# A change to a kernel

A Trainium2 kernel in Tile. Each change is traced through the code before it is run; then its result is given, and at the end why.

## The inputs

From the reference program:

~~~python
D_MODEL = 1024
BATCH = 1
SEQ = 256
DEPTH = 2
SGU_CHUNK = 128
SGU_GROUPS = 4
SGU_WIDTH = 512
SGU_GROUP_W = SGU_WIDTH // SGU_GROUPS
SSM_WIDTH = 512
SSM_GROUP = 16
SSM_GROUPS = SSM_WIDTH // SSM_GROUP
SSM_STATE = 64
DT_MIN = 0.001
DT_MAX = 0.1
ATT_HEADS = 8
HEAD_DIM = 64
ATT_WIDTH = ATT_HEADS * HEAD_DIM
MOBA_BLOCK = 256
MOBA_TOPK = 3
Q_CHUNK = 128
N_BRANCH = 3
IN_COLS = 2 * SGU_WIDTH + SSM_WIDTH + 3 * ATT_WIDTH + N_BRANCH * D_MODEL
D_FF = -(-8 * D_MODEL // (3 * 256)) * 256
DN_ALPHA = (2 * DEPTH) ** 0.25
DN_BETA = (8 * DEPTH) ** -0.25
LN_EPS = 1e-5
NEG_INF = -1e30
kernel_name = "gated_hybrid_gmlp_s5_moba_deepnorm"
~~~

The reference program's inputs, by name, type and shape:

~~~text
x: float32 [1, 256, 1024]
w_in: float32 [2, 1024, 6144]
sgu_ln_g: float32 [2, 512]
sgu_ln_b: float32 [2, 512]
sgu_w: float32 [2, 4, 128, 128]
sgu_b: float32 [2, 4, 128]
ssm_lambda_re: float32 [2, 32, 64]
ssm_lambda_im: float32 [2, 32, 64]
ssm_log_dt: float32 [2, 32]
ssm_b_re: float32 [2, 32, 64, 16]
ssm_b_im: float32 [2, 32, 64, 16]
ssm_c_re: float32 [2, 32, 16, 64]
ssm_c_im: float32 [2, 32, 16, 64]
ssm_d: float32 [2, 512]
glu_w: float32 [2, 512, 512]
glu_b: float32 [2, 512]
w_branch_a: float32 [2, 512, 1024]
w_branch_b: float32 [2, 512, 1024]
w_branch_c: float32 [2, 512, 1024]
w_out: float32 [2, 1024, 1024]
ln1_g: float32 [2, 1024]
ln1_b: float32 [2, 1024]
ffn_w1: float32 [2, 1024, 2816]
ffn_w3: float32 [2, 1024, 2816]
ffn_w2: float32 [2, 2816, 1024]
ln2_g: float32 [2, 1024]
ln2_b: float32 [2, 1024]
~~~

## The kernel

This version passes the check below. Parts that the changes do not touch are left out, as marked.

~~~python
import math
from contextlib import ExitStack
import concourse.bass as bass
import concourse.tile as tile
from concourse import mybir
from concourse._compat import with_exitstack
from concourse.masks import make_identity
F32 = mybir.dt.float32
F32R = mybir.dt.float32r
I32 = mybir.dt.int32
AF = mybir.ActivationFunctionType
OP = mybir.AluOpType
AX = mybir.AxisListType
P = 128
D = 1024
S = 256
DEPTH = 2
KD = D // P
FFT = 22
ALPHA = (2 * DEPTH) ** 0.25
EPS = 1e-5
GC = 0.044715
GS = math.sqrt(2.0 / math.pi)
BIG = 2.56e32
RAW, NSP, LOOK = 4, 6, 4
SSM_AT, SSM_STEP = (12.5, 8.5), (2.35, 2.6)
ATT_AT, ATT_STEP = 16.5, 2.3
W2_STEP = (3, 2, 2, 2, 2, 2, 2, 2, 1)
def on_pool(i):
    l, i = divmod(i, NPC)
    if l == 0 and i < 9:
        return i % 2 == 0 and i >= 2
    return i in ON_POOL
ON_POOL = (0, 1, 2, 3, 72, 73, 74, 75)
def piece_plan():
    plan = []
    plan += [("in_as", 2560, q) for q in range(4)]
    plan += [("in_ws", 1024 + P * m, 0) for m in range(4)]
    plan += [("in_ws", 2048 + P * m, 0) for m in range(4)]
    plan += [("in_ws", 1536 + P * m, 0) for m in range(4)]
    plan += [("in_as", 512, q) for q in range(4)]
    plan += [("in_ws", P * m, 0) for m in range(4)]
    for b in (0, 2):
        for c in range(2):
            plan += [("in_as", 3072 + b * D + 512 * c, q) for q in range(4)]
            plan += [("br" + "abc"[b], 512 * c, q) for q in range(2)]
    plan += [("in_as", 3072 + D + 512 * c, q) for c in range(2) for q in range(4)]
    plan += [("glu", m, 0) for m in range(2)]
    plan += [("brb", 512 * c, q) for c in range(2) for q in range(2)]
    plan += [("out", 512 * c, q) for c in range(2) for q in range(4)]
    plan += [("w1as", 0, q) for q in range(4)] + [("w3as", 0, q) for q in range(4)]
    done = 0
    for i in range(9):
        m = 4 + 2 * i
        plan += [("w1", m, 0), ("w1", m + 1, 0), ("w3", m, 0), ("w3", m + 1, 0)]
        plan += [("w2", kk, 0) for kk in range(done, done + W2_STEP[i])]
        done += W2_STEP[i]
    plan += [("w2", kk, 0) for kk in range(done, FFT)]
    return plan
PLAN = piece_plan()
NPC = len(PLAN)
class Weights:
    def __init__(self, nc, pool, wts):
        self.nc, self.pool, self.wts = nc, pool, wts
        self.n = DEPTH * NPC
        self.raw, self.split = {}, {}
        self.nr = self.ns = self.at = self.fin = 0
    def load(self, upto):
        while self.nr < min(upto, self.n):
            t = self.pool.tile([P, 1024], F32, tag="raw", name=f"raw{self.nr}", bufs=RAW)
            self.nc.sync.dma_start(t, self.wts[self.nr])
            self.raw[self.nr] = t
            self.nr += 1
    def advance(self):
        nc = self.nc
        while self.ns < min(self.at + LOOK, self.fin + NSP, self.n):
            i = self.ns
            self.load(i + 1)
            t = self.raw.pop(i)
            hi = self.pool.tile([P, 1024], F32R, tag="whi", name=f"whi{i}", bufs=NSP)
            lo = self.pool.tile([P, 1024], F32R, tag="wlo", name=f"wlo{i}", bufs=NSP)
            nc.scalar.activation(hi, t, AF.Copy)
            eng = nc.gpsimd if on_pool(i) else nc.vector
            eng.tensor_tensor(lo, t, hi.bitcast(F32), OP.subtract)
            self.split[i] = (hi, lo)
            self.ns += 1
            self.load(i + 1 + RAW)
    def get(self, what):
        assert PLAN[self.at % NPC][0] == what, (PLAN[self.at % NPC], what)
        self.at += 1
        self.advance()
        return self.split.pop(self.at - 1)
    def finish(self):
        self.fin += 1
        self.advance()
class Flow:
    def __init__(self):
        self.pos, self.n, self.events = 0.0, 0, []
    def at(self, t, f):
        self.events.append((t, self.n, f))
        self.n += 1
    def after(self, d, f):
        self.at(self.pos + d, f)
    def tick(self, d=0.5):
        self.pos += d
        while True:
            due = [e for e in self.events if e[0] <= self.pos + 1e-9]
            if not due:
                return
            e = min(due, key=lambda e: e[:2])
            self.events.remove(e)
            e[2]()
@with_exitstack
def tile_hybrid_trunk(ctx: ExitStack, tc: tile.TileContext, x, xt, wts, prm, sbc, sgw, sgb, lng, sgl, out):
    nc = tc.nc
    V, A, G, T_ = nc.vector, nc.scalar, nc.gpsimd, nc.tensor
    cp = ctx.enter_context(tc.tile_pool(name="cp", bufs=1))
    wp = ctx.enter_context(tc.tile_pool(name="wp", bufs=1))
    sp = ctx.enter_context(tc.tile_pool(name="sp", bufs=1))
    psum = ctx.enter_context(tc.tile_pool(name="psum", bufs=1, space=bass.MemoryType.PSUM))
    ctx.enter_context(tc.manual_schedule())
    def work(tag, shape=(P, 512), name=None, bufs=2):
        return sp.tile(list(shape), F32, tag=tag, name=name or tag, bufs=bufs)
    turn = {}
    def bank(group, name):
        n = turn.get(group, 0)
        turn[group] = n + 1
        return psum.tile([P, 512], F32, tag=f"b{group[n % len(group)]}", name=name)
    MAIN, PV, BU, SC, PY, PT, TR = (0, 1, 2), (3,), (4,), (5,), (6,), (7,), (4, 5)
    ACC, FF, TRF = (0, 1, 2, 3), (4, 5, 6, 7), (6, 7)
    W = Weights(nc, wp, wts)
    fl = Flow()
    tick, after = fl.tick, fl.after
    prs = cp.tile([P, 56 * DEPTH], F32, name="prs")
    xT = cp.tile([P, 2, KD, S], F32R, name="xT")
    xres = [cp.tile([P, D], F32, name=f"xres{t}") for t in range(2)]
    ident = cp.tile([P, P], F32, name="ident")
    dist = cp.tile([P, 384], F32, name="dist")
    mhalf = cp.tile([P, 1], F32, name="mhalf")
    cpad = cp.tile([P, 2, 16, 32], F32, name="cpad")
    xtmp = [wp.tile([P, 1024], F32, tag="raw", name=f"xt{i}", bufs=RAW) for i in range(2)]
    nc.sync.dma_start(xtmp[0], xt[0])
    W.load(1)
    nc.sync.dma_start(prs, prm)
    nc.sync.dma_start(xtmp[1], xt[1])
    W.load(2)
    def split_x(src, t, k0, n=4):
        hi = xT[:, 0, k0:k0 + n, t * P:(t + 1) * P]
        A.activation(hi, src, AF.Copy)
        V.tensor_tensor(xT[:, 1, k0:k0 + n, t * P:(t + 1) * P], src, hi.bitcast(F32), OP.subtract)
    def x_first(t):
        for h in range(2):
            split_x(xtmp[t].rearrange("p (k s) -> p k s", k=8)[:, 4 * h:4 * h + 4, :], t, 4 * h)
    x_first(0)
    W.at = -2
    W.advance()
    x_first(1)
    W.at = 0
    for t in range(2):
        nc.sync.dma_start(xres[t], x[t])
    make_identity(nc, ident)
    G.iota(dist[:, 0:128], pattern=[[-1, 128]], base=0, channel_multiplier=1, allow_small_or_imprecise_dtypes=True)
    G.iota(dist[:, 128:384], pattern=[[-1, 256]], base=128, channel_multiplier=1, allow_small_or_imprecise_dtypes=True)
    G.affine_select(dist[:, 0:128], dist[:, 0:128], pattern=[[-1, 128]], compare_op=OP.is_ge, fill=BIG,
                    base=0, channel_multiplier=1)
    G.affine_select(dist[:, 128:384], dist[:, 128:384], pattern=[[-1, 256]], compare_op=OP.is_ge, fill=BIG,
                    base=128, channel_multiplier=1)
    G.memset(mhalf, -0.5)
    G.memset(cpad, 0.0)
    NS = DEPTH * 16
    par = {n: cp.tile([P, NS], F32, name="par_" + n) for n in ("r", "c", "s", "cr", "ci")}
    d_half = cp.tile([P, 4 * DEPTH], F32, name="d_half")
    gb_half = cp.tile([P, 4 * DEPTH], F32, name="gb_half")
    ops = []
    def ssm_params():
        lre, lim, ldt = prs[:, 0:NS], prs[:, NS:2 * NS], prs[:, 2 * NS:3 * NS]
        scr = work("gq", name="scr", bufs=3)
        free = [scr[:, NS * i:NS * i + NS] for i in range(512 // NS)]
        def ts(o, i, s1, op0, s2=None, op1=None):
            if s2 is None:
                ops.append(lambda: V.tensor_scalar(o, i, s1, None, op0))
            else:
                ops.append(lambda: V.tensor_scalar(o, i, s1, s2, op0, op1))
        def tt(*a):
            ops.append(lambda: V.tensor_tensor(*a))
        def stt(*a):
            ops.append(lambda: V.scalar_tensor_tensor(*a))
# ... lines 188 to 190 left out
        def horner(o, z, cs):
            ts(o, z, cs[0], OP.mult)
            for c in cs[1:]:
                stt(o, o, c, z, OP.add, OP.mult)
        def exp_parts(z):
            ts(ta, z, 89.0, OP.min, -104.0, OP.max)
            ts(tb, ta, 1.0 / math.log(2.0), OP.mult, magic, OP.add)
            ts(tb, tb, magic, OP.subtract)
            stt(ta, tb, -0.693359375, ta, OP.mult, OP.add)
            stt(ta, tb, 2.12194440e-4, ta, OP.mult, OP.add)
            horner(em, ta, [1.0 / math.factorial(k) for k in range(8, 0, -1)])
            ts(tb, tb, 128.0, OP.min, -127.0, OP.max)
            ts(ti, tb, 127.0, OP.add, 8388608.0, OP.mult)
            return ti.bitcast(F32)
# ... lines 205 to 244 left out
    def run_ops(n):
        for f in ops[:n]:
            f()
        del ops[:n]
    def mm(o, l, r, start, stop):
        T_.matmul(o, l, r, start=start, stop=stop, skip_group_check=True)
    def mm3(o, wh, wl, ah, al, start, stop, w_moves):
        prods = ((wh, ah), (wh, al), (wl, ah))
        for n, (w, a) in enumerate(prods):
            l, r = (a, w) if w_moves else (w, a)
            mm(o, l, r, start and n == 0, stop and n == 2)
    def act_stationary(what, lhs, ktiles, evac, order="kt", mid=None, group=None, name="pa"):
        npc = ktiles // 2
        outs = [None, None]
        pcs = []
        def go(q, t):
            if q == 0:
                outs[t] = bank(group or MAIN, f"{name}{t}")
            h, l = pcs[q]
            for kk in range(2):
                k = 2 * q + kk
                mm3(outs[t], h[:, 512 * kk:512 * kk + 512], l[:, 512 * kk:512 * kk + 512],
                    lhs(0, k, t), lhs(1, k, t), k == 0, k == ktiles - 1, True)
            if q == npc - 1:
                after(1.0, lambda: evac(t, outs[t]))
        if order == "kt":
            for q in range(npc):
                pcs.append(W.get(what))
                go(q, 0)
                tick()
                go(q, 1)
                W.finish()
                tick()
        else:
            for q in range(npc):
                pcs.append(W.get(what))
                if q == npc - 1 and mid:
                    mid()
                go(q, 0)
                tick()
            for q in range(npc):
                go(q, 1)
                W.finish()
                tick()
    def x_lhs(part, k, t):
        return xT[:, part, k, t * P:(t + 1) * P]
    def w_stationary(what, o):
        h, l = W.get(what)
        for k in range(KD):
            mm3(o, h[:, P * k:P * k + P], l[:, P * k:P * k + P], xT[:, 0, k, :], xT[:, 1, k, :],
                k == 0, k == KD - 1, False)
            if k == 3:
                tick()
        W.finish()
        tick()
    def ws_pair(what, name, group=None):
        b = bank(group or MAIN, name).rearrange("p (m s) -> p m s", m=2)
        for m in range(2):
            w_stationary(what, b[:, m, :])
        return b
    def gelu2(o, src, half=False, then=None, d=0.5):
        shp = list(src.shape)
        q = work("gq", name="gq", bufs=3)[:, :math.prod(shp[1:])]
        if len(shp) == 3:
            q = q.rearrange("p (a b) -> p a b", a=shp[1])
        A.activation(q, src, AF.Square, scale=math.sqrt(GC * (4 if half else 1)))
        def f1():
            V.scalar_tensor_tensor(q, q, 1.0, src, OP.add, OP.mult)
            A.activation(q, q, AF.Tanh, scale=GS * (2 if half else 1))
            after(d, f2)
        def f2():
            V.scalar_tensor_tensor(o, q, 1.0, src, OP.add, OP.mult)
            if then:
                after(d, then)
        after(d, f1)
    def rstd_of(st, eps):
        mv = sp.tile([P, 2], F32, tag="mv", name="mv", bufs=2)
        V.bn_aggr(mv, st)
        ve = sp.tile([P, 1], F32, tag="ve", name="ve", bufs=2)
        G.tensor_scalar(ve, mv[:, 1:2], eps, None, OP.add)
        rs = sp.tile([P, 1], F32, tag="rs", name="rs", bufs=2)
        G.tensor_tensor(rs, ve, mhalf, OP.pow)
        return mv[:, 0:1], rs
    lns = {}
    def ln_half(t, h, ps):
        c = slice(512 * h, 512 * h + 512)
        if h == 0:
            lns[t] = sp.tile([P, 2, 6], F32, tag="bst", name="bst", bufs=2)
        V.scalar_tensor_tensor(xres[t][:, c], xres[t][:, c], ALPHA, ps, OP.mult, OP.add)
        V.bn_stats(lns[t][:, h, :], xres[t][:, c])
    def ln_fin(t, gb, last):
        y = xres[t]
        mu, rs = rstd_of(lns.pop(t), EPS)
        for h in range(2):
            c = slice(512 * h, 512 * h + 512)
            V.scalar_tensor_tensor(y[:, c], y[:, c], mu, gb[0][:, c], OP.subtract, OP.mult)
            V.scalar_tensor_tensor(y[:, c], y[:, c], rs, gb[1][:, c], OP.mult, OP.add)
            if last:
                nc.sync.dma_start(out[t * P:(t + 1) * P, c], y[:, c])
    def tr4(src, group, name):
        b = bank(group, name).rearrange("p (k s) -> p k s", k=4)
        for k in range(4):
            T_.transpose(b[:, k, :], src[:, P * k:P * k + P], ident)
        return b
    def x_transpose(t, h, group):
        b = tr4(xres[t][:, 512 * h:512 * h + 512], group, "xtp")
        split_x(b, t, 4 * h)
    def split(hi, lo, src, scale=None):
        if scale is None:
            A.activation(hi, src, AF.Copy)
            V.tensor_tensor(lo, src, hi.bitcast(F32), OP.subtract)
        else:
            A.activation(hi, src, AF.Copy, scale=scale)
            V.scalar_tensor_tensor(lo, src, scale, hi.bitcast(F32), OP.mult, OP.subtract)
    def bcast(dst, src, n):
        nc.sync.dma_start(dst, bass.AP(tensor=src.tensor, offset=src.offset, ap=[[0, P], [1, n]]))
    def br_tiles(name):
        return [sp.tile([P, 4, S], F32R, tag="br" + s, name=name + s, bufs=2) for s in "hl"]
    def ssm_load(l):
        bst = work("tg", name="bst", bufs=4).rearrange("p (c i h) -> p c i h", c=2, i=16)
        nc.sync.dma_start(bst.rearrange("p c i h -> p (c i h)"), sbc[l, 0])
        cst = work("tg", name="cst", bufs=4).rearrange("p (c i h) -> p c i h", c=2, i=16)
        nc.sync.dma_start(cst.rearrange("p c i h -> p (c i h)"), sbc[l, 1])
        return bst, cst
    def ssm_bbar(l, bst, cst):
        bb = sp.tile([P, 2, 16, 32], F32, tag="qT", name="bb")
        G.memset(bb, 0.0)
        bq = work("gq", (P, 2, 16, 16), name="bq", bufs=3)
        lc = slice(16 * l, 16 * l + 16)
        bc = {n: par[n][:, lc].unsqueeze(2).to_broadcast([P, 16, 16]) for n in ("cr", "ci")}
        for c in range(2):
            G.tensor_tensor(bq[:, 0], bst[:, 0], bc["cr" if c == 0 else "ci"], OP.mult)
            G.tensor_tensor(bq[:, 1], bst[:, 1], bc["ci" if c == 0 else "cr"], OP.mult)
            for q in range(2):
                pr = slice(64 * q, 64 * q + 64)
                G.tensor_tensor(bb[pr, c, :, 16 * q:16 * q + 16], bq[pr, 0], bq[pr, 1],
                                OP.subtract if c == 0 else OP.add)
        for c in range(2):
            for q in range(2):
                G.tensor_scalar(cpad[64 * q:64 * q + 64, c, :, 16 * q:16 * q + 16], cst[64 * q:64 * q + 64, c],
                                0.5 if c == 0 else -0.5, None, OP.mult)
        return bb
    def b_transpose(bb, group):
        bt = [cp.tile([P, 2, 4, P], F32R, tag="bt" + s, name="bt" + s) for s in "hl"]
        for c in range(2):
            b = tr4(bb[:, c].rearrange("p i h -> p (i h)"), group, "btp")
            split(bt[0][:, c], bt[1][:, c], b)
        return bt
    def table_ops(l, tab, tm, E, i0, n):
        todo = []
        jj = slice(i0, i0 + n)
# ... lines 396 to 398 left out
        def step(m, ii, w):
            cm = tab[:, ii, 0:1, m - 1:m].to_broadcast([P, w, 2, m])
            sm = tab[:, ii, 1:2, m - 1:m].to_broadcast([P, w, 2, m])
            nw = tab[:, ii, :, m:2 * m]
            u = tm[:, :w * 2 * m].rearrange("p (i c t) -> p i c t", i=w, c=2)
            E.tensor_tensor(u, tab[:, ii, :, 0:m], sm, OP.mult)
            E.tensor_tensor(nw, tab[:, ii, :, 0:m], cm, OP.mult)
            E.tensor_tensor(nw[:, :, 0], nw[:, :, 0], u[:, :, 1], OP.subtract)
            E.tensor_tensor(nw[:, :, 1], nw[:, :, 1], u[:, :, 0], OP.add)
        m = 1
        while m < P:
            w = min(n, 256 // m)
            for i in range(i0, i0 + n, w):
                todo.append(lambda m=m, i=i, w=w: step(m, slice(i, i + w), w))
            m *= 2
        return todo
    tab = cp.tile([P, 16, 2, P], F32, name="tab")
    prep = {}
    bst0 = ssm_load(0)
    tm0 = [work("gq", name=f"tm{i}", bufs=3) for i in range(2)]
    for i in range(14):
        fl.at(0.5 * i, lambda: run_ops(6))
    def prep0():
        prep["bb"] = ssm_bbar(0, *bst0)
        for f in table_ops(0, tab, tm0[1], G, 8, 8):
            f()
        dv = table_ops(0, tab, tm0[0], V, 0, 8)
        for n in range(0, len(dv), 2):
            after(0.5 + 0.25 * n, lambda n=n: [f() for f in dv[n:n + 2]])
    fl.at(7.0, prep0)
    fl.at(10.0, lambda: prep.update(bt=b_transpose(prep["bb"], TR)))
    late = None
    for l in range(DEPTH):
        turn.clear()
        base = float(l * NPC)
        fl.pos = base
        def at(t, f):
            fl.at(base + t, f)
        sg_g = work("tg", name="sg_g", bufs=4)
        sg_b = work("tg", name="sg_b", bufs=4)
        bcast(sg_g, sgl[l, 0], 512)
        bcast(sg_b, sgl[l, 1], 512)
        wtr = sp.tile([P, 4, P], F32, tag="wtr", name="wtr")
        nc.sync.dma_start(wtr, sgw[l])
        at(2, lambda: G.affine_select(wtr, wtr, pattern=[[0, 4], [1, P]], compare_op=OP.is_ge, fill=0.0,
                                      base=0, channel_multiplier=-1))
        sgbt = sp.tile([P, 4, P], F32, tag="sgbt", name="sgbt")
        bcast(sgbt.rearrange("p g t -> p (g t)"), sgb[l], 512)
        vt = [sp.tile([P, 512], F32, tag=f"vt{t}", name=f"vt{t}") for t in range(2)]
        act_stationary("in_as", x_lhs, KD, lambda t, b: A.activation(vt[t], b, AF.Copy), order="tk", mid=late)
        uT = [sp.tile([P, 4, S], F32R, tag="uT" + s, name="uT" + s) for s in "hl"]
        for m2 in range(2):
            b = ws_pair("in_ws", "pu")
            mc = slice(2 * m2, 2 * m2 + 2)
            after(0.5, lambda b=b, mc=mc: split(uT[0][:, mc, :], uT[1][:, mc, :], b))
        zt = []
        zf = sp.tile([P, 4, S], F32, tag="zf", name="zf")
        ss = {}
        def ssm_bu(i):
            j, r = divmod(i, 4)
            rr = slice(32 * r, 32 * r + 32)
            bt = prep["bt"]
            b = bank(BU, "pbu")
            for c in range(2):
                mm3(b[:, c * S:c * S + S], bt[0][rr, c, j, :], bt[1][rr, c, j, :], uT[0][rr, j, :], uT[1][rr, j, :],
                    True, True, False)
            ss[i] = b.rearrange("p (c h s) -> p c h s", c=2, h=2)
        def cs_of(i):
            return [tab[:, i, c, :].unsqueeze(1).unsqueeze(1).to_broadcast([P, 2, 2, P]) for c in range(2)]
        def ssm_demod(i):
            b, cs = ss[i], cs_of(i)
            a1 = work("sa", (P, 2, 2, P))
            a2 = work("sb", (P, 2, 2, P))
            v = work("sv", (P, 2, 2, P), bufs=1)
            V.tensor_tensor(a1, b, cs[0], OP.mult)
            V.tensor_tensor(a2, b, cs[1], OP.mult)
            G.tensor_tensor(v[:, 0], a1[:, 0], a2[:, 1], OP.add)
            G.tensor_tensor(v[:, 1], a1[:, 1], a2[:, 0], OP.subtract)
            ss[i] = v
        def ssm_scan(i):
            v = ss[i]
            g = work("sg", (P, 2, 2, P), bufs=1)
            rb = par["r"][:, 16 * l + i:16 * l + i + 1].to_broadcast([P, P])
            for c in range(2):
                V.tensor_tensor_scan(g[:, c, 0], rb, v[:, c, 0], 0.0, OP.mult, OP.add)
            ini = sp.tile([P, 2, 2], F32, tag="ini", name="ini", bufs=2)
            e = g[:, :, 0, P - 1]
            V.tensor_scalar(ini[:, 0], e, tab[:, i, 1, P - 1:P], None, OP.mult)
            V.scalar_tensor_tensor(ini[:, 1, 0:1], e[:, 0:1], tab[:, i, 0, P - 1:P], ini[:, 0, 1:2], OP.mult, OP.subtract)
            V.scalar_tensor_tensor(ini[:, 1, 1:2], e[:, 1:2], tab[:, i, 0, P - 1:P], ini[:, 0, 0:1], OP.mult, OP.add)
            for c in range(2):
                V.tensor_tensor_scan(g[:, c, 1], rb, v[:, c, 1], ini[:, 1, c:c + 1], OP.mult, OP.add)
            ss[i] = g
        def ssm_mod(i):
            g, cs = ss[i], cs_of(i)
            a1 = work("sa", (P, 2, 2, P))
            a2 = work("sb", (P, 2, 2, P))
            h = work("sh", (P, 2, 2, P))
            V.tensor_tensor(a1, g, cs[0], OP.mult)
            V.tensor_tensor(a2, g, cs[1], OP.mult)
            G.tensor_tensor(h[:, 0], a1[:, 0], a2[:, 1], OP.subtract)
            G.tensor_tensor(h[:, 1], a1[:, 1], a2[:, 0], OP.add)
            ss[i] = h
        ys = {}
        def ssm_y(i):
            j, r = divmod(i, 4)
            h = ss.pop(i)
            if r == 0:
                ys[j] = bank(PY, "py")
            o = ys[j][32 * r:32 * r + 32, 0:S]
            for c in range(2):
                T_.matmul(o, cpad[:, c, i, :], h[:, c].rearrange("p h s -> p (h s)"), start=c == 0, stop=c == 1,
                          skip_group_check=True, tile_position=(0, 32 * r))
            if r == 3:
                after(0.5, lambda: ssm_z(j))
        def ssm_z(j):
            xh = work("gx", (P, S), bufs=1)
            dd = d_half[:, 4 * l + j:4 * l + j + 1]
            V.scalar_tensor_tensor(xh, uT[0][:, j, :].bitcast(F32), dd, ys[j][:, 0:S], OP.mult, OP.add)
            V.scalar_tensor_tensor(xh, uT[1][:, j, :].bitcast(F32), dd, xh, OP.mult, OP.add)
            gelu2(zf[:, j, :], xh, half=True, then=lambda: fl.at(max(fl.pos, base + 37 + j), lambda: z_split(j)))
        def z_split(j):
            if not zt:
                zt.extend(br_tiles("z"))
            split(zt[0][:, j, :], zt[1][:, j, :], zf[:, j, :])
        for i in range(16):
            t0 = SSM_AT[l] + SSM_STEP[l] * i
            at(t0, lambda i=i: ssm_bu(i))
            at(t0 + 1, lambda i=i: ssm_demod(i))
            at(t0 + 2, lambda i=i: ssm_scan(i))
            at(t0 + 2.5, lambda i=i: ssm_mod(i))
            at(t0 + 4, lambda i=i: ssm_y(i))
        kT = sp.tile([P, 4, S], F32, tag="kT", name="kT")
        qT = None
        for n, sc in enumerate((1.0, 0.125)):
            if n == 1:
                qT = sp.tile([P, 4, S], F32, tag="qT", name="qT")
            for m2 in range(2):
                b = ws_pair("in_ws", "pkq")
                dst = (kT, qT)[n][:, 2 * m2:2 * m2 + 2, :]
# ... lines 539 to 541 left out
        def att_s(h):
            m, o = divmod(h, 2)
            rr = slice(64 * o, 64 * o + 64)
            b = bank(SC, "pss")
            T_.matmul(b[:, 0:128], qT[rr, m, 0:P], kT[rr, m, 0:P], start=True, stop=True, skip_group_check=True)
            T_.matmul(b[:, 128:384], qT[rr, m, P:S], kT[rr, m, :], start=True, stop=True, skip_group_check=True)
            at_s[h] = b
        def att_max(h):
            sc = work("as", (P, 384))
            V.scalar_tensor_tensor(sc, dist, -(2.0 ** -(h + 1)), at_s[h][:, 0:384], OP.mult, OP.add)
            st = sp.tile([P, 3, 2], F32, tag="ast", name="ast", bufs=3)
            seg = [sc[:, 0:128], sc[:, 128:384]]
            for i in range(2):
                V.tensor_reduce(st[:, 0, i:i + 1], seg[i], AX.X, OP.max, negate=True)
            for i in range(2):
                A.activation(seg[i], seg[i], AF.Exp, bias=st[:, 0, i:i + 1], accum_out=st[:, 1, i:i + 1])
            at_s[h] = sc, st, seg
        def att_norm(h):
            sc, st, seg = at_s[h]
            V.reciprocal(st[:, 2], st[:, 1])
            for i in range(2):
                G.tensor_scalar(seg[i], seg[i], st[:, 2, i:i + 1], None, OP.mult)
        def att_t(h):
            sc = at_s.pop(h)[0]
            b = bank(PT, "ppt")
            for i in range(3):
                T_.transpose(b[:, P * i:P * i + P], sc[:, P * i:P * i + P], ident)
            pt = work("at", (P, 384), bufs=1)
            A.activation(pt, b[:, 0:384], AF.Copy)
            at_s[h] = pt
        def att_v(h):
            m, o = divmod(h, 2)
            pt = at_s.pop(h)
            if o == 0:
                at_o[m] = bank(PV, "ppv")
            po = at_o[m][64 * o:64 * o + 64]
            hc = slice(64 * h, 64 * h + 64)
            tp = (0, 64 * o)
            T_.matmul(po[:, 0:256], vt[0][:, hc], pt[:, 0:256], start=True, stop=False, skip_group_check=True,
                      tile_position=tp)
            T_.matmul(po[:, 128:256], vt[1][:, hc], pt[:, 256:384], start=False, stop=True, skip_group_check=True,
                      tile_position=tp)
            if o == 1:
                if not brc:
                    brc.extend(br_tiles("brc"))
                after(0.5, lambda: split(brc[0][:, m, :], brc[1][:, m, :], at_o[m][:, 0:S]))
        for h in range(8):
# ... lines 589 to 592 left out
            at(t0 + 3, lambda h=h: att_t(h))
            at(t0 + 4, lambda h=h: att_v(h))
        vv = sp.tile([P, 2, 512], F32, tag="mrg", name="vv", bufs=2)
        def sg_ln(t):
            y = vv[:, t, :]
            st = sp.tile([P, 2, 6], F32, tag="bst", name="bst", bufs=2)
            V.bn_stats(st[:, 0, :], y)
            mu, rs = rstd_of(st[:, 0:1, :], 4 * EPS)
            V.scalar_tensor_tensor(y, y, mu, sg_g, OP.subtract, OP.mult)
            after(0.5, lambda: V.scalar_tensor_tensor(y, y, rs, sg_b, OP.mult, OP.add))
        act_stationary("in_as", x_lhs, KD, lambda t, b: gelu2(vv[:, t, :], b, then=lambda: sg_ln(t)))
        uu = sp.tile([P, 4, S], F32, tag="mrg", name="uu", bufs=2)
        for m2 in range(2):
            b = ws_pair("in_ws", "psu")
            after(0.5, lambda b=b, m2=m2: gelu2(uu[:, 2 * m2:2 * m2 + 2, :], b))
        bra = br_tiles("bra")
        def sgu_mix(t, d):
            b = bank(PT, "pmx").rearrange("p (g t) -> p g t", g=4)
            for g in range(4):
                T_.matmul(b[:, g, :], vv[:, t, P * g:P * g + P], wtr[:, g, :], start=True, stop=True,
                          skip_group_check=True)
            def f():
                tm = work("gq", (P, 4, P), name="sgm", bufs=3)
                V.tensor_tensor(tm, b, sgbt, OP.add)
                tcs = slice(t * P, t * P + P)
                V.scalar_tensor_tensor(tm, uu[:, :, tcs], 0.5, tm, OP.mult, OP.mult)
                split(bra[0][:, :, tcs], bra[1][:, :, tcs], tm)
            after(d, f)
        at(24.5, lambda: sgu_mix(0, 1.5))
        at(26.5, lambda: sgu_mix(1, 0.5))
        merged = []
        def gates(c):
            tg = [None, None]
            def evac(t, b):
                tg[t] = work("tg", name=f"tg{t}", bufs=4)
                A.activation(tg[t], b, AF.Tanh, scale=0.5)
            act_stationary("in_as", x_lhs, KD, evac, name="pg")
            return tg
        def merge(t, c, tg, ps, first):
            cc = slice(512 * c, 512 * c + 512)
            if first:
                V.scalar_tensor_tensor(merged[t][:, cc], tg, 1.0, ps, OP.add, OP.mult)
            else:
                V.scalar_tensor_tensor(tg, tg, 1.0, ps, OP.add, OP.mult)
                G.tensor_tensor(merged[t][:, cc], merged[t][:, cc], tg, OP.add)
        def br_lhs(br):
            return lambda part, k, t: br[part][:, k, t * P:(t + 1) * P]
        for n, (b, br) in enumerate((("a", bra), ("c", brc))):
            for c in range(2):
                tg = gates(c)
                if n == c == 0:
                    merged = [sp.tile([P, D], F32, tag="mrg", name=f"mg{t}", bufs=2) for t in range(2)]
                act_stationary("br" + b, br_lhs(br), 4,
                               lambda t, ps, c=c, tg=tg, n=n: merge(t, c, tg[t], ps, n == 0), name="pb")
        tgb = [gates(c) for c in range(2)]
        brb = br_tiles("brb")
        def glu_evac(b, m2):
            t = work("gq", (P, 2, S), name="gl", bufs=3)
            for m in range(2):
                mi = 2 * m2 + m
                A.activation(t[:, m], b[:, m], AF.Tanh, scale=0.5, bias=gb_half[:, 4 * l + mi:4 * l + mi + 1])
            mc = slice(2 * m2, 2 * m2 + 2)
            V.scalar_tensor_tensor(t, t, 1.0, zf[:, mc, :], OP.add, OP.mult)
            split(brb[0][:, mc, :], brb[1][:, mc, :], t, 0.5)
        for m2 in range(2):
            h_, l_ = W.get("glu")
            b = bank(MAIN, "pglu").rearrange("p (m s) -> p m s", m=2)
            for m in range(2):
                for k in range(4):
                    c0 = (4 * m + k) * P
                    mm3(b[:, m, :], h_[:, c0:c0 + P], l_[:, c0:c0 + P], zt[0][:, k, :], zt[1][:, k, :],
                        k == 0, k == 3, False)
                if m == 1:
                    W.finish()
                    after(0.5, lambda b=b, m2=m2: glu_evac(b, m2))
                tick()
        def m_transpose(t, h):
            b = tr4(merged[t][:, 512 * h:512 * h + 512], TR, "mtp")
            ks, tcs = slice(4 * h, 4 * h + 4), slice(t * P, t * P + P)
            split(xT[:, 0, ks, tcs], xT[:, 1, ks, tcs], b, 0.5)
        pcs = []
        def branch_b(t, c):
            o = bank(MAIN, f"pbb{t}{c}")
            for q in range(2):
                if t == 0:
# ... lines 678 to 695 left out
        gb1 = []
        def load_gb(gb, n):
            for i in range(2):
                gb.append(sp.tile([P, D], F32, tag="mrg", name=f"ln{n}{i}", bufs=2))
                bcast(gb[i], lng[l, n, i], D)
        def out_mid():
            m_transpose(1, 0)
            m_transpose(1, 1)
            load_gb(gb1, 0)
        act_stationary("out", x_lhs, KD, lambda t, b: ln_half(t, 0, b), order="tk", mid=out_mid, name="po")
        def out_evac(t, b):
            ln_half(t, 1, b)
            ln_fin(t, gb1, False)
        act_stationary("out", x_lhs, KD, out_evac, order="tk", name="po")
        for h in range(2):
            x_transpose(0, h, TRF)
        tick(0.5)
        fl.pos -= 0.5
        turn.clear()
        gb2 = []
        def swi(o, p1, p3, then):
            t = work("sa", name="swt")
            if len(p1.shape) == 3:
                t = t.rearrange("p (a b) -> p a b", a=p1.shape[1])
            A.activation(t, p1, AF.Tanh, scale=0.5)
            def f():
                V.scalar_tensor_tensor(t, t, 1.0, p1, OP.add, OP.mult)
                V.tensor_tensor(o, t, p3, OP.mult)
                after(0.5, then)
            after(0.5, f)
        hT = {}
        h0 = br_tiles("h0")
        for i in range(4):
            hT[i] = (h0, i)
        p1 = {}
        act_stationary("w1as", x_lhs, KD, p1.__setitem__, order="tk", group=FF, name="p1",
                       mid=lambda: [x_transpose(1, h, TRF) for h in range(2)])
        def h_first(t, p3):
            hh = work("sb", name="hh")
            def tr():
                b = tr4(hh, TRF, "htp")
                tcs = slice(t * P, t * P + P)
                after(0.5, lambda: split(h0[0][:, :, tcs], h0[1][:, :, tcs], b, 0.5))
            swi(hh, p1[t], p3, lambda: after(0.5, tr))
        act_stationary("w3as", x_lhs, KD, h_first, order="tk", group=FF, name="p3")
        after(1.0, lambda: load_gb(gb2, 1))
        if l + 1 < DEPTH:
            def prep1():
                bs = ssm_load(l + 1)
                def f():
                    prep["bb"] = ssm_bbar(l + 1, *bs)
                    for f_ in table_ops(l + 1, tab, work("gq", name="tm", bufs=3), G, 0, 16):
                        f_()
                after(2.0, f)
            after(6.0, prep1)
            after(30.0, lambda: prep.update(bt=b_transpose(prep["bb"], TRF)))
        a2 = {}
        def w2_part(kk, t, c, pc):
            if kk == 0:
                a2[t, c] = bank(ACC, f"f{t}{c}")
            tiles, i = hT[kk]
            cs = slice(512 * c, 512 * c + 512)
            mm3(a2[t, c], pc[0][:, cs], pc[1][:, cs], tiles[0][:, i, t * P:(t + 1) * P],
                tiles[1][:, i, t * P:(t + 1) * P], kk == 0, kk == FFT - 1, True)
        done = 0
        for i in range(9):
            pp = [ws_pair(w, "p" + w, FF) for w in ("w1", "w3")]
            if i % 2 == 0:
                hc = br_tiles("hc")
            hh = work("sb", (P, 2, S), name="hh2")
            s = slice(2 * (i % 2), 2 * (i % 2) + 2)
            after(0.5, lambda hh=hh, pp=pp, hc=hc, s=s: swi(
                hh, pp[0], pp[1], lambda: split(hc[0][:, s, :], hc[1][:, s, :], hh, 0.5)))
            for k in range(2):
                hT[4 + 2 * i + k] = (hc, 2 * (i % 2) + k)
            for _ in range(W2_STEP[i]):
                pc = W.get("w2")
                for t in range(2):
                    for c in range(2):
# ... lines 775 to 779 left out
        last = []
        for t in range(2):
            for c in range(2):
                for n, kk in enumerate(range(done, FFT)):
                    if t == c == 0:
                        last.append(W.get("w2"))
                    w2_part(kk, t, c, last[n])
                    if t == c == 1:
                        W.finish()
                    tick(0.25)
                after(0.25, lambda t=t, c=c: ln_half(t, c, a2[t, c]))
            after(0.25, lambda t=t: ln_fin(t, gb2, l == DEPTH - 1))
        if l < DEPTH - 1:
            x_transpose(0, 0, TRF)
            x_transpose(0, 1, TRF)
            late = lambda: [x_transpose(1, h, TR) for h in range(2)]
        tick(1.0)
        fl.pos = base + NPC
    assert not fl.events
_ARGS = ["x", "xt", "wts", "prm", "sbc", "sgw", "sgb", "lng", "sgl"]
def layout(inp):
# ... lines 801 to 809 left out
    def act_st(w, c, q):
        return w[256 * q:256 * q + 256, c:c + 512].reshape(2, P, 512).transpose(1, 0, 2).reshape(P, 1024)
    def w_st(w, c):
        return w[:, c:c + P].reshape(-1, P, P).transpose(1, 0, 2).reshape(P, -1)
# ... lines 814 to 834 left out
    def states(z):
        return z.reshape(DEPTH, 16, P).transpose(2, 0, 1).reshape(P, DEPTH * 16)
    def chans(z):
        return z.reshape(DEPTH, 4, P).transpose(2, 0, 1).reshape(P, DEPTH * 4)
# ... lines 839 to 851 left out
def kernel(**inputs):
# ... lines 853 to 859 left out
    for name in _ARGS:
        v = data[name]
        arrays[f"in_{name}_dram"] = v
        args.append(nc.dram_tensor(f"in_{name}_dram", v.shape, _mybir.dt.from_np(v.dtype), kind="ExternalInput").ap())
    args.append(nc.dram_tensor("out_0_dram", (S, D), _mybir.dt.float32, kind="ExternalOutput").ap())
# ... lines 865 to 869 left out
~~~

## The check

Each version is built for the chip and then run in the instruction-level simulator with its race detector on. The run must end, and the outputs must be finite and agree with the reference within bounds. A version can fail by a data race, a semaphore race, a deadlock, NaN or inf, wrong values, a read of memory that it has not written, or a refusal by the build. The simulator fills memory that was never written with NaN and refuses most reads of bytes that still belong to an earlier tile. Tile gives a tile its slot at its first write; tiles of one tag take their slots in the order in which the code first writes them, while other ready work may be reordered; a deadlock over slots is found when the kernel is built.

## Change 1, to the kernel above

~~~diff
--- before.py
+++ after.py
@@ -22,8 +22,8 @@
 GC = 0.044715
 GS = math.sqrt(2.0 / math.pi)
 BIG = 2.56e32
-RAW, NSP, LOOK = 4, 6, 4
-SSM_AT, SSM_STEP = (12.5, 8.5), (2.35, 2.6)
+RAW, NSP, LOOK = 6, 6, 4
+SSM_AT, SSM_STEP = (12.5, 8.5), (2.25, 2.55)
 ATT_AT, ATT_STEP = 16.5, 2.3
 W2_STEP = (3, 2, 2, 2, 2, 2, 2, 2, 1)
 def on_pool(i):
@@ -44,8 +44,9 @@
         for c in range(2):
             plan += [("in_as", 3072 + b * D + 512 * c, q) for q in range(4)]
             plan += [("br" + "abc"[b], 512 * c, q) for q in range(2)]
-    plan += [("in_as", 3072 + D + 512 * c, q) for c in range(2) for q in range(4)]
+    plan += [("in_as", 3072 + D, q) for q in range(4)] + [("in_as", 3072 + D + 512, q) for q in range(2)]
     plan += [("glu", m, 0) for m in range(2)]
+    plan += [("in_as", 3072 + D + 512, q) for q in range(2, 4)]
     plan += [("brb", 512 * c, q) for c in range(2) for q in range(2)]
     plan += [("out", 512 * c, q) for c in range(2) for q in range(4)]
     plan += [("w1as", 0, q) for q in range(4)] + [("w3as", 0, q) for q in range(4)]
@@ -127,13 +128,13 @@
         turn[group] = n + 1
         return psum.tile([P, 512], F32, tag=f"b{group[n % len(group)]}", name=name)
     MAIN, PV, BU, SC, PY, PT, TR = (0, 1, 2), (3,), (4,), (5,), (6,), (7,), (4, 5)
-    ACC, FF, TRF = (0, 1, 2, 3), (4, 5, 6, 7), (6, 7)
+    ACC, FF, TRF, GL = (0, 1, 2, 3), (4, 5, 6, 7), (6, 7), (5, 7)
     W = Weights(nc, wp, wts)
     fl = Flow()
     tick, after = fl.tick, fl.after
     prs = cp.tile([P, 56 * DEPTH], F32, name="prs")
     xT = cp.tile([P, 2, KD, S], F32R, name="xT")
-    xres = [cp.tile([P, D], F32, name=f"xres{t}") for t in range(2)]
+    xres = [None, None]
     ident = cp.tile([P, P], F32, name="ident")
     dist = cp.tile([P, 384], F32, name="dist")
     mhalf = cp.tile([P, 1], F32, name="mhalf")
@@ -156,8 +157,6 @@
     W.advance()
     x_first(1)
     W.at = 0
-    for t in range(2):
-        nc.sync.dma_start(xres[t], x[t])
     make_identity(nc, ident)
     G.iota(dist[:, 0:128], pattern=[[-1, 128]], base=0, channel_multiplier=1, allow_small_or_imprecise_dtypes=True)
     G.iota(dist[:, 128:384], pattern=[[-1, 256]], base=128, channel_multiplier=1, allow_small_or_imprecise_dtypes=True)
@@ -275,6 +274,8 @@
                 go(q, 1)
                 W.finish()
                 tick()
+                if q == npc // 2 - 1 and mid:
+                    mid()
         else:
             for q in range(npc):
                 pcs.append(W.get(what))
@@ -332,15 +333,15 @@
             lns[t] = sp.tile([P, 2, 6], F32, tag="bst", name="bst", bufs=2)
         V.scalar_tensor_tensor(xres[t][:, c], xres[t][:, c], ALPHA, ps, OP.mult, OP.add)
         V.bn_stats(lns[t][:, h, :], xres[t][:, c])
-    def ln_fin(t, gb, last):
+    def ln_fin(t, gb, store=None):
         y = xres[t]
         mu, rs = rstd_of(lns.pop(t), EPS)
         for h in range(2):
             c = slice(512 * h, 512 * h + 512)
             V.scalar_tensor_tensor(y[:, c], y[:, c], mu, gb[0][:, c], OP.subtract, OP.mult)
             V.scalar_tensor_tensor(y[:, c], y[:, c], rs, gb[1][:, c], OP.mult, OP.add)
-            if last:
-                nc.sync.dma_start(out[t * P:(t + 1) * P, c], y[:, c])
+            if store is not None:
+                nc.sync.dma_start(store[t][:, c], y[:, c])
     def tr4(src, group, name):
         b = bank(group, name).rearrange("p (k s) -> p k s", k=4)
         for k in range(4):
@@ -367,7 +368,7 @@
         nc.sync.dma_start(cst.rearrange("p c i h -> p (c i h)"), sbc[l, 1])
         return bst, cst
     def ssm_bbar(l, bst, cst):
-        bb = sp.tile([P, 2, 16, 32], F32, tag="qT", name="bb")
+        bb = sp.tile([P, 2, 16, 32], F32, tag="zf", name="bb")
         G.memset(bb, 0.0)
         bq = work("gq", (P, 2, 16, 16), name="bq", bufs=3)
         lc = slice(16 * l, 16 * l + 16)
@@ -412,6 +413,9 @@
                 todo.append(lambda m=m, i=i, w=w: step(m, slice(i, i + w), w))
             m *= 2
         return todo
+    dram = ctx.enter_context(tc.tile_pool(name="dram", bufs=1, space=bass.MemoryType.DRAM))
+    keep = [dram.tile([P, D], F32, name=f"keep{t}") for t in range(2)]
+    outs = [out[t * P:(t + 1) * P] for t in range(2)]
     tab = cp.tile([P, 16, 2, P], F32, name="tab")
     prep = {}
     bst0 = ssm_load(0)
@@ -434,16 +438,16 @@
         fl.pos = base
         def at(t, f):
             fl.at(base + t, f)
-        sg_g = work("tg", name="sg_g", bufs=4)
-        sg_b = work("tg", name="sg_b", bufs=4)
-        bcast(sg_g, sgl[l, 0], 512)
-        bcast(sg_b, sgl[l, 1], 512)
-        wtr = sp.tile([P, 4, P], F32, tag="wtr", name="wtr")
-        nc.sync.dma_start(wtr, sgw[l])
-        at(2, lambda: G.affine_select(wtr, wtr, pattern=[[0, 4], [1, P]], compare_op=OP.is_ge, fill=0.0,
-                                      base=0, channel_multiplier=-1))
-        sgbt = sp.tile([P, 4, P], F32, tag="sgbt", name="sgbt")
-        bcast(sgbt.rearrange("p g t -> p (g t)"), sgb[l], 512)
+        sg = {}
+        def load_sg():
+            for n, src in (("g", sgl[l, 0]), ("b", sgl[l, 1]), ("s", sgb[l])):
+                sg[n] = work("tg", name="sg_" + n, bufs=4)
+                bcast(sg[n], src, 512)
+            sg["w"] = sp.tile([P, 4, P], F32, tag="wtr", name="wtr")
+            nc.sync.dma_start(sg["w"], sgw[l])
+            after(2.0, lambda: G.affine_select(sg["w"], sg["w"], pattern=[[0, 4], [1, P]], compare_op=OP.is_ge,
+                                               fill=0.0, base=0, channel_multiplier=-1))
+        at(12.0, load_sg)
         vt = [sp.tile([P, 512], F32, tag=f"vt{t}", name=f"vt{t}") for t in range(2)]
         act_stationary("in_as", x_lhs, KD, lambda t, b: A.activation(vt[t], b, AF.Copy), order="tk", mid=late)
         uT = [sp.tile([P, 4, S], F32R, tag="uT" + s, name="uT" + s) for s in "hl"]
@@ -452,7 +456,7 @@
             mc = slice(2 * m2, 2 * m2 + 2)
             after(0.5, lambda b=b, mc=mc: split(uT[0][:, mc, :], uT[1][:, mc, :], b))
         zt = []
-        zf = sp.tile([P, 4, S], F32, tag="zf", name="zf")
+        zf = []
         ss = {}
         def ssm_bu(i):
             j, r = divmod(i, 4)
@@ -467,9 +471,9 @@
             return [tab[:, i, c, :].unsqueeze(1).unsqueeze(1).to_broadcast([P, 2, 2, P]) for c in range(2)]
         def ssm_demod(i):
             b, cs = ss[i], cs_of(i)
-            a1 = work("sa", (P, 2, 2, P))
-            a2 = work("sb", (P, 2, 2, P))
-            v = work("sv", (P, 2, 2, P), bufs=1)
+            a1 = work("sa", (P, 2, 2, P), bufs=1)
+            a2 = work("sb", (P, 2, 2, P), bufs=1)
+            v = work("sv", (P, 2, 2, P), bufs=2)
             V.tensor_tensor(a1, b, cs[0], OP.mult)
             V.tensor_tensor(a2, b, cs[1], OP.mult)
             G.tensor_tensor(v[:, 0], a1[:, 0], a2[:, 1], OP.add)
@@ -491,8 +495,8 @@
             ss[i] = g
         def ssm_mod(i):
             g, cs = ss[i], cs_of(i)
-            a1 = work("sa", (P, 2, 2, P))
-            a2 = work("sb", (P, 2, 2, P))
+            a1 = work("sa", (P, 2, 2, P), bufs=1)
+            a2 = work("sb", (P, 2, 2, P), bufs=1)
             h = work("sh", (P, 2, 2, P))
             V.tensor_tensor(a1, g, cs[0], OP.mult)
             V.tensor_tensor(a2, g, cs[1], OP.mult)
@@ -516,18 +520,20 @@
             dd = d_half[:, 4 * l + j:4 * l + j + 1]
             V.scalar_tensor_tensor(xh, uT[0][:, j, :].bitcast(F32), dd, ys[j][:, 0:S], OP.mult, OP.add)
             V.scalar_tensor_tensor(xh, uT[1][:, j, :].bitcast(F32), dd, xh, OP.mult, OP.add)
-            gelu2(zf[:, j, :], xh, half=True, then=lambda: fl.at(max(fl.pos, base + 37 + j), lambda: z_split(j)))
+            if not zf:
+                zf.append(sp.tile([P, 4, S], F32, tag="zf", name="zf"))
+            gelu2(zf[0][:, j, :], xh, half=True, then=lambda: fl.at(max(fl.pos, base + 37 + j), lambda: z_split(j)))
         def z_split(j):
             if not zt:
                 zt.extend(br_tiles("z"))
-            split(zt[0][:, j, :], zt[1][:, j, :], zf[:, j, :])
+            split(zt[0][:, j, :], zt[1][:, j, :], zf[0][:, j, :])
         for i in range(16):
             t0 = SSM_AT[l] + SSM_STEP[l] * i
             at(t0, lambda i=i: ssm_bu(i))
             at(t0 + 1, lambda i=i: ssm_demod(i))
             at(t0 + 2, lambda i=i: ssm_scan(i))
             at(t0 + 2.5, lambda i=i: ssm_mod(i))
-            at(t0 + 4, lambda i=i: ssm_y(i))
+            at(t0 + 4.5, lambda i=i: ssm_y(i))
         kT = sp.tile([P, 4, S], F32, tag="kT", name="kT")
         qT = None
         for n, sc in enumerate((1.0, 0.125)):
@@ -560,13 +566,13 @@
             sc, st, seg = at_s[h]
             V.reciprocal(st[:, 2], st[:, 1])
             for i in range(2):
-                G.tensor_scalar(seg[i], seg[i], st[:, 2, i:i + 1], None, OP.mult)
+                A.activation(seg[i], seg[i], AF.Copy, scale=st[:, 2, i:i + 1])
         def att_t(h):
             sc = at_s.pop(h)[0]
             b = bank(PT, "ppt")
             for i in range(3):
                 T_.transpose(b[:, P * i:P * i + P], sc[:, P * i:P * i + P], ident)
-            pt = work("at", (P, 384), bufs=1)
+            pt = work("at", (P, 384))
             A.activation(pt, b[:, 0:384], AF.Copy)
             at_s[h] = pt
         def att_v(h):
@@ -598,8 +604,8 @@
             st = sp.tile([P, 2, 6], F32, tag="bst", name="bst", bufs=2)
             V.bn_stats(st[:, 0, :], y)
             mu, rs = rstd_of(st[:, 0:1, :], 4 * EPS)
-            V.scalar_tensor_tensor(y, y, mu, sg_g, OP.subtract, OP.mult)
-            after(0.5, lambda: V.scalar_tensor_tensor(y, y, rs, sg_b, OP.mult, OP.add))
+            V.scalar_tensor_tensor(y, y, mu, sg["g"], OP.subtract, OP.mult)
+            after(0.5, lambda: V.scalar_tensor_tensor(y, y, rs, sg["b"], OP.mult, OP.add))
         act_stationary("in_as", x_lhs, KD, lambda t, b: gelu2(vv[:, t, :], b, then=lambda: sg_ln(t)))
         uu = sp.tile([P, 4, S], F32, tag="mrg", name="uu", bufs=2)
         for m2 in range(2):
@@ -609,24 +615,29 @@
         def sgu_mix(t, d):
             b = bank(PT, "pmx").rearrange("p (g t) -> p g t", g=4)
             for g in range(4):
-                T_.matmul(b[:, g, :], vv[:, t, P * g:P * g + P], wtr[:, g, :], start=True, stop=True,
+                T_.matmul(b[:, g, :], vv[:, t, P * g:P * g + P], sg["w"][:, g, :], start=True, stop=True,
                           skip_group_check=True)
             def f():
                 tm = work("gq", (P, 4, P), name="sgm", bufs=3)
-                V.tensor_tensor(tm, b, sgbt, OP.add)
+                V.tensor_tensor(tm, b, sg["s"].rearrange("p (g t) -> p g t", g=4), OP.add)
                 tcs = slice(t * P, t * P + P)
                 V.scalar_tensor_tensor(tm, uu[:, :, tcs], 0.5, tm, OP.mult, OP.mult)
                 split(bra[0][:, :, tcs], bra[1][:, :, tcs], tm)
             after(d, f)
         at(24.5, lambda: sgu_mix(0, 1.5))
         at(26.5, lambda: sgu_mix(1, 0.5))
+        def load_x():
+            for t in range(2):
+                xres[t] = sp.tile([P, D], F32, tag=("kT", "qT")[t], name=f"xres{t}")
+                nc.sync.dma_start(xres[t], x[t] if l == 0 else keep[t])
+        at(ATT_AT + ATT_STEP * 7 + 8, load_x)
         merged = []
-        def gates(c):
+        def gates(c, mid=None):
             tg = [None, None]
             def evac(t, b):
                 tg[t] = work("tg", name=f"tg{t}", bufs=4)
                 A.activation(tg[t], b, AF.Tanh, scale=0.5)
-            act_stationary("in_as", x_lhs, KD, evac, name="pg")
+            act_stationary("in_as", x_lhs, KD, evac, mid=mid, name="pg")
             return tg
         def merge(t, c, tg, ps, first):
             cc = slice(512 * c, 512 * c + 512)
@@ -644,7 +655,7 @@
                     merged = [sp.tile([P, D], F32, tag="mrg", name=f"mg{t}", bufs=2) for t in range(2)]
                 act_stationary("br" + b, br_lhs(br), 4,
                                lambda t, ps, c=c, tg=tg, n=n: merge(t, c, tg[t], ps, n == 0), name="pb")
-        tgb = [gates(c) for c in range(2)]
+        tgb = [gates(0)]
         brb = br_tiles("brb")
         def glu_evac(b, m2):
             t = work("gq", (P, 2, S), name="gl", bufs=3)
@@ -652,20 +663,22 @@
                 mi = 2 * m2 + m
                 A.activation(t[:, m], b[:, m], AF.Tanh, scale=0.5, bias=gb_half[:, 4 * l + mi:4 * l + mi + 1])
             mc = slice(2 * m2, 2 * m2 + 2)
-            V.scalar_tensor_tensor(t, t, 1.0, zf[:, mc, :], OP.add, OP.mult)
+            V.scalar_tensor_tensor(t, t, 1.0, zf[0][:, mc, :], OP.add, OP.mult)
             split(brb[0][:, mc, :], brb[1][:, mc, :], t, 0.5)
-        for m2 in range(2):
-            h_, l_ = W.get("glu")
-            b = bank(MAIN, "pglu").rearrange("p (m s) -> p m s", m=2)
-            for m in range(2):
-                for k in range(4):
-                    c0 = (4 * m + k) * P
-                    mm3(b[:, m, :], h_[:, c0:c0 + P], l_[:, c0:c0 + P], zt[0][:, k, :], zt[1][:, k, :],
-                        k == 0, k == 3, False)
-                if m == 1:
-                    W.finish()
-                    after(0.5, lambda b=b, m2=m2: glu_evac(b, m2))
-                tick()
+        def glu():
+            for m2 in range(2):
+                h_, l_ = W.get("glu")
+                b = bank(GL, "pglu").rearrange("p (m s) -> p m s", m=2)
+                for m in range(2):
+                    for k in range(4):
+                        c0 = (4 * m + k) * P
+                        mm3(b[:, m, :], h_[:, c0:c0 + P], l_[:, c0:c0 + P], zt[0][:, k, :], zt[1][:, k, :],
+                            k == 0, k == 3, False)
+                    if m == 1:
+                        W.finish()
+                        after(0.5, lambda b=b, m2=m2: glu_evac(b, m2))
+                    tick()
+        tgb.append(gates(1, glu))
         def m_transpose(t, h):
             b = tr4(merged[t][:, 512 * h:512 * h + 512], TR, "mtp")
             ks, tcs = slice(4 * h, 4 * h + 4), slice(t * P, t * P + P)
@@ -705,7 +718,7 @@
         act_stationary("out", x_lhs, KD, lambda t, b: ln_half(t, 0, b), order="tk", mid=out_mid, name="po")
         def out_evac(t, b):
             ln_half(t, 1, b)
-            ln_fin(t, gb1, False)
+            ln_fin(t, gb1)
         act_stationary("out", x_lhs, KD, out_evac, order="tk", name="po")
         for h in range(2):
             x_transpose(0, h, TRF)
@@ -714,7 +727,7 @@
         turn.clear()
         gb2 = []
         def swi(o, p1, p3, then):
-            t = work("sa", name="swt")
+            t = work("sa", name="swt", bufs=1)
             if len(p1.shape) == 3:
                 t = t.rearrange("p (a b) -> p a b", a=p1.shape[1])
             A.activation(t, p1, AF.Tanh, scale=0.5)
@@ -731,12 +744,12 @@
         act_stationary("w1as", x_lhs, KD, p1.__setitem__, order="tk", group=FF, name="p1",
                        mid=lambda: [x_transpose(1, h, TRF) for h in range(2)])
         def h_first(t, p3):
-            hh = work("sb", name="hh")
+            hh = work(("sb", "sg")[t], name="hh", bufs=1)
             def tr():
                 b = tr4(hh, TRF, "htp")
                 tcs = slice(t * P, t * P + P)
                 after(0.5, lambda: split(h0[0][:, :, tcs], h0[1][:, :, tcs], b, 0.5))
-            swi(hh, p1[t], p3, lambda: after(0.5, tr))
+            swi(hh, p1[t], p3, lambda: after(1.0, tr))
         act_stationary("w3as", x_lhs, KD, h_first, order="tk", group=FF, name="p3")
         after(1.0, lambda: load_gb(gb2, 1))
         if l + 1 < DEPTH:
@@ -762,7 +775,7 @@
             pp = [ws_pair(w, "p" + w, FF) for w in ("w1", "w3")]
             if i % 2 == 0:
                 hc = br_tiles("hc")
-            hh = work("sb", (P, 2, S), name="hh2")
+            hh = work("sb", (P, 2, S), name="hh2", bufs=1)
             s = slice(2 * (i % 2), 2 * (i % 2) + 2)
             after(0.5, lambda hh=hh, pp=pp, hc=hc, s=s: swi(
                 hh, pp[0], pp[1], lambda: split(hc[0][:, s, :], hc[1][:, s, :], hh, 0.5)))
@@ -788,7 +801,7 @@
                         W.finish()
                     tick(0.25)
                 after(0.25, lambda t=t, c=c: ln_half(t, c, a2[t, c]))
-            after(0.25, lambda t=t: ln_fin(t, gb2, l == DEPTH - 1))
+            after(0.25, lambda t=t: ln_fin(t, gb2, keep if l < DEPTH - 1 else outs))
         if l < DEPTH - 1:
             x_transpose(0, 0, TRF)
             x_transpose(0, 1, TRF)
~~~

### Trace

1. Diff in order:
- `RAW` 4→6 (tag "raw"); `SSM_STEP` (2.25, 2.55).
- The plan puts the two "glu" pieces between quarters 2 and 3 of the last gate block; `GL` = banks 5, 7.
- `xres` leaves pool cp; its initial load goes; `act_stationary` "kt" gains `mid`.
- `ln_fin` stores to `store`; `bb` moves from tag qT to zf; DRAM tiles `keep` and views `outs` appear.
- `load_sg` at 12.0 replaces the early loads; the third bias goes to tag tg.
- `zf` becomes lazy; "sa" and "sb" get one buffer, "sv" two; `ssm_y` moves to +4.5.
- `att_norm` moves to ScalarE; "at" gets two buffers.
- `load_x` fills `xres` under tags kT, qT at 40.6; `glu` becomes a mid call.
- `hh` uses sb/sg, with `tr` 0.5 later; `ln_fin` callers change.

2. Space per partition: raw +8 KiB; xres in cp −8 KiB; tag sgbt −2; sa −2; sb −2; sv +2; at +1.5. The total falls by 2.5 KiB. `xres` is 1024×4 = 4 KiB, equal to kT's 4×256×4. `bb` is 2×16×32×4 = 4 KiB, equal to zf. All printed users of sa, sb, sg now say `bufs=1`.

3. Raw slots: could a DMA wait for a reader that comes after it? First writes run xt0, raw0, xt1, raw1. In `W.advance()` with at = −2, i = 0 calls `load(7)`: raw2 and raw3 take the last two slots, raw4 takes xt0's, raw5 raw0's, raw6 raw1's, whose reader, the split at i = 1, is emitted later. That reader needs raw1's DMA, already ahead in the sync queue, and ACT and VectorE work that needs xt0 and raw0, also ahead. i = 1 calls `load(8)`, so raw7 takes xt1's slot, whose reader `x_first(1)` also needs only DMAs that are ahead. No loop of waits forms. Mid-run, after popping i, raws i+1..i+6 are six tiles in six slots.

4. Piece order against `get`. Positions: v 4, u/k/q to 16, gmlp to 24, branch a to 36, c to 48, gates b0 to 52. `gates(1, glu)` gets q0 (52), q1 (53), and at `q == npc // 2 - 1` = 1 runs `glu` at 54, then q2, q3. The plan reads in_as×2, glu×2, in_as×2. Names and columns match, and each piece is finished before the next `get`, so the six split slots keep draining.

5. Does `glu` at 54 read `zt` before its write? Layer 0, i = 15: t0 = 12.5 + 33.75 = 46.25; `ssm_y` at 50.75 fires on the 51.0 tick; `ssm_z` 51.5, f1 52, f2 52.5, `z_split(3)` 53.0. Layer 1: 8.5 + 38.25 = 46.75; y 51.25 fires 51.5; z 52, 52.5, 53, split 53.5. Both precede 54, with half a unit left in layer 1. The first trip i = 0 is far earlier.

6. Does the moved glu collide in PSUM? Gates hold two MAIN banks; `GL` uses 5 then 7. Bank 5 was the scores, last started near 33; bank 7 the transposes, last near 36. `glu_evac` runs at 55 and 56, and `brb` is needed from 58. `m_transpose` wants 4 and 5 later, after that evacuation, with Tile ordering the reuse. MAIN rotation shifts by two; the gate banks are evacuated at 58 and 58.5, and the first branch-b bank is the one freed by gates b0. `branch_b` is partly left out; its inner lines are not judged.

7. Tag zf: order bb(0), zf(0), bb(1), zf(1). bb(0)'s reader `b_transpose` is at 10; zf's first write comes after i = 3's y, at 12.5 + 6.75 + 4.5. zf(0)'s last reader is `glu_evac` at 56; bb(1)'s memset comes after w3as, at 78 plus. bb(1) is transposed 30 units on, near 108 < 136. Names agree: `zf[0]` in `gelu2`, `z_split` and `glu_evac`, the append coming first.

8. Tags kT, qT: `load_x` at 16.5 + 16.1 + 8 = 40.6. The last head starts at 32.6, so `att_s(7)` is emitted earlier than the load; kT and qT have no printed reader after it. `ln_half` at "out" begins after 62, when `xres[t]` is a tile. At the layer end, `x_transpose(0, ...)` and, inside layer 1's first block, `late` read the old `xres`; layer 1's kT is written from about position 8 and its `xres` only at 40.6, so `late` still finds the old handles. The slots are freed only after the keep DMAs too.

9. `keep`: is the DRAM round trip ordered? The Trainium skill's DMA page says two DMAs on one queue are not ordered and that the reader must wait for the first's completion semaphore. `keep` is a pool tile, written by `store[t][:, c]` for both halves and read whole by `keep[t]` in layer 1, so Tile tracks the read after write and emits the wait. All 1024 columns are written first. Layer 0 reads x; layer 1 stores to `outs`, both halves of both t.

10. Tag tg, four slots: bst, cst, g, b; s needs bst's, read by `ssm_bbar` at 7.0, before 12.0. The gates' tg0 at 28 takes cst's; tg1 takes g's, last read about 22; the next pair needs b (22.5) and s (27). Later `tgb` holds four, which are free before layer 1's `ssm_load` once merges are done. `wtr` is loaded at 12, masked at 14, read at 24.5; g and b are read near 22.

11. One-buffer sa and sb: `demod(i)` at t0+1 writes a1, a2; GpSimd reads them into v; `mod(i)` at t0+2.5 rewrites them after that read; `demod(i+1)` is at t0+3.25. GpSimd's v work precedes VectorE's scan and waits for nothing later, so there is no cycle. `h` with two slots: h(i+2) is written at t0+7, after `ssm_y(i)` at t0+4.5.

12. `h_first`: with go(3,0) at T, evac(0) is at T+1, f T+1.5, `tr` T+3 on bank 6, which f released. evac(1) is at T+3, f T+3.5, `tr` T+5 on bank 7, split T+5.5. The first w2 piece is at T+6.5, so h0 is written first. sa is free at T+1.5 before T+3; the two `hh` tiles have separate tags.

13. `att_norm`: ScalarE Copy with a [P,1] SBUF scale. The Trainium skill's ScalarE page allows scale as a per-partition pointer. A same-engine read after VectorE's `reciprocal` crosses engines, and Tile gives the wait; `att_t` follows through tracked tile accesses.

14. Weighing: no step reaches a fault. The riskiest access is layer 1's `glu` read of `zt` j = 3, closed by `z_split` at 53.5 before the call at 54; next is the `keep` read, closed by tile tracking. Residual doubt lies in the omitted lines. The forecast is that the check is passed.

Verdict before the run: it passes the check (chance of passing: 83 in 100).

### Result

The version passed the check.

## Why change 1 passed

A near version deadlocked:

~~~text
DeadlockException: Deadlock detected!
Tile sgbt_151 (needed by I-152, InstDMACopy from kernel.py::361) is waiting for a slot of tag 'tg' of pool 'sp' (bufs=4); all of that tag's slots are held by bst_139, cst_141, sg_b_146, sg_g_145.
If the tiles on a line above must be live at the same time, raise bufs= for their tag or give some of them another tag.
  line 878, in kernel: with _tile.TileContext(nc) as tc:
~~~

From that version to this one (the hunks that bear on the fault; 2 others are left out):

~~~diff
--- before.py
+++ after.py
@@ -439,14 +439,14 @@
         def at(t, f):
             fl.at(base + t, f)
-        sg_g = work("tg", name="sg_g", bufs=4)
-        sg_b = work("tg", name="sg_b", bufs=4)
-        bcast(sg_g, sgl[l, 0], 512)
-        bcast(sg_b, sgl[l, 1], 512)
-        wtr = sp.tile([P, 4, P], F32, tag="wtr", name="wtr")
-        nc.sync.dma_start(wtr, sgw[l])
-        at(2, lambda: G.affine_select(wtr, wtr, pattern=[[0, 4], [1, P]], compare_op=OP.is_ge, fill=0.0,
-                                      base=0, channel_multiplier=-1))
-        sgbt = work("tg", (P, 4, P), name="sgbt", bufs=4)
-        bcast(sgbt.rearrange("p g t -> p (g t)"), sgb[l], 512)
+        sg = {}
+        def load_sg():
+            for n, src in (("g", sgl[l, 0]), ("b", sgl[l, 1]), ("s", sgb[l])):
+                sg[n] = work("tg", name="sg_" + n, bufs=4)
+                bcast(sg[n], src, 512)
+            sg["w"] = sp.tile([P, 4, P], F32, tag="wtr", name="wtr")
+            nc.sync.dma_start(sg["w"], sgw[l])
+            after(2.0, lambda: G.affine_select(sg["w"], sg["w"], pattern=[[0, 4], [1, P]], compare_op=OP.is_ge,
+                                               fill=0.0, base=0, channel_multiplier=-1))
+        at(12.0, load_sg)
         vt = [sp.tile([P, 512], F32, tag=f"vt{t}", name=f"vt{t}") for t in range(2)]
         act_stationary("in_as", x_lhs, KD, lambda t, b: A.activation(vt[t], b, AF.Copy), order="tk", mid=late)
~~~

The easiest place to break was tag "tg" with its four slots. Change 1 brings a fifth early tile into it: after `bst` and `cst` come the gain, the bias and now `sgb`. `at(12.0, load_sg)` keeps this right. `prep0`, at `fl.at(7.0, prep0)`, has by then issued `ssm_bbar(0, *bst0)`, the reader that lets `bst` go, so the third `bcast` finds a slot that earlier work frees.

The near version wrote the same tile, `sgbt = work("tg", (P, 4, P), name="sgbt", bufs=4)`, at the head of the layer, before any tick. The message says that it waits for a "tg" slot while `bst_139`, `cst_141`, `sg_b_146` and `sg_g_145` hold all four. Their readers come later: `ssm_bbar` at 7.0 and `sg_ln` near 22.

The message does not print the rest of the cycle. Likely, the weight loads stand behind that DMA on `nc.sync`. VectorE work that needs those weights then stands before the parameter work that `ssm_bbar` needs.

The rule, from the message and the code, is that a slot wait must be met by work that does not itself stand behind the waiter. The kernel before the change gave `sgbt` its own tag.

The trace in hindsight. The forecast was right. Step 10 decided it: "s needs bst's, read by `ssm_bbar` at 7.0, before 12.0" is the line that the near version lacked.

Step 8 is false in "layer 1's kT is written from about position 8": its first `ws_pair` starts at 8 and returns at 10, so the write comes no earlier. The closure holds, since `late` runs near 1.5. Step 13 is false in "A same-engine read": VectorE writes the reciprocal and ScalarE reads it.

Step 14 ranked `zt` as riskiest; its half unit of margin recounts correctly, but the near failure lay in "tg". Step 6 left `branch_b` unjudged, and step 9 rested on Tile tracking the DRAM tile. The pass settles both for the simulator; the chip was not run.

To carry over. When a tile moves into a shared tag, list the tag's first writes in code order and check that the reader freeing the needed slot does not itself stand behind the new write, directly or, under `tc.manual_schedule()`, through work that waits on the queue that this write blocks.
